# A change to a kernel

A Trainium2 kernel in Tile for eight cores. Each change is traced through the code before it is run; then its result is given, and at the end why.

## The inputs

From the reference program:

~~~python
D_MODEL = 1024
BATCH = 1
SEQ = 512
DEPTH = 2
CTX_LEN = 256
GRID_W = 64
N_MIXERS = 3
N_MOD = 9
MACARON_WEIGHT = 0.5
D_FF = 256 * ((8 * D_MODEL // 3 + 255) // 256)
NORM_EPS = 1e-6
ROPE_THETA = 10000.0
Q_BLOCK = 128
DA_HEAD_DIM = 64
DA_HEADS = D_MODEL // (2 * DA_HEAD_DIM)
DA_WIDTH = DA_HEADS * 2 * DA_HEAD_DIM
HG_KEY = 128
HG_VAL = 128
HG_HEADS = D_MODEL // HG_VAL
HG_KW = HG_HEADS * HG_KEY
HG_VW = HG_HEADS * HG_VAL
HG_CHUNK = 64
GQA_HEAD_DIM = 128
GQA_Q_HEADS = D_MODEL // GQA_HEAD_DIM
GQA_KV_HEADS = GQA_Q_HEADS // 4
GQA_GROUP = GQA_Q_HEADS // GQA_KV_HEADS
GQA_Q_W = GQA_Q_HEADS * GQA_HEAD_DIM
GQA_KV_W = GQA_KV_HEADS * GQA_HEAD_DIM
N_DA = (DEPTH + N_MIXERS - 1) // N_MIXERS
N_HG = (DEPTH + N_MIXERS - 2) // N_MIXERS
N_GQA = (DEPTH + N_MIXERS - 3) // N_MIXERS
kernel_name = "hybrid_interleaved_dit_block"
_drawn_inputs = setup_float32
def setup_float32(seed: int = 0) -> dict:
    key = jax.random.key(0)
    ks = jax.random.split(key, 24)
    def nrm(k, shape, scale):
        return scale * jax.random.normal(k, shape, jnp.float32)
    def gain(k, shape):
        return 1.0 + 0.02 * jax.random.normal(k, shape, jnp.float32)
    return {
        "x": nrm(ks[0], (BATCH, SEQ, D_MODEL), 1.0),
        "c": nrm(ks[1], (BATCH, D_MODEL), 1.0),
        "ctx": nrm(ks[2], (BATCH, CTX_LEN, D_MODEL), 1.0),
        "c_ctx": nrm(ks[3], (D_MODEL,), 1.0),
        "w_mod": nrm(ks[4], (DEPTH, D_MODEL, N_MOD * D_MODEL), 0.5 * D_MODEL ** -0.5),
        "b_mod": nrm(ks[5], (DEPTH, N_MOD * D_MODEL), 0.01),
        "norm_g": gain(ks[6], (DEPTH, 6, D_MODEL)),
        "ffn_w_in": nrm(ks[7], (DEPTH, 2, D_MODEL, 2 * D_FF), D_MODEL ** -0.5),
        "ffn_w_out": nrm(ks[8], (DEPTH, 2, D_FF, D_MODEL), D_FF ** -0.5),
        "da_w_qkv": nrm(ks[9], (N_DA, D_MODEL, 3 * DA_WIDTH), D_MODEL ** -0.5),
        "da_lambda": nrm(ks[10], (N_DA, 4, DA_HEAD_DIM), 0.1),
        "da_subln": gain(ks[11], (N_DA, 2 * DA_HEAD_DIM)),
        "da_w_o": nrm(ks[12], (N_DA, DA_WIDTH, D_MODEL), DA_WIDTH ** -0.5),
        "hg_w_in": nrm(ks[13], (N_HG, D_MODEL, 3 * HG_KW + 2 * HG_VW), D_MODEL ** -0.5),
        "hg_lower_bound": nrm(ks[14], (2, DEPTH, HG_KW), 0.5),
        "hg_norm": gain(ks[15], (N_HG, HG_VAL)),
        "hg_w_o": nrm(ks[16], (N_HG, HG_VW, D_MODEL), HG_VW ** -0.5),
        "gqa_w_qkv": nrm(ks[17], (N_GQA, D_MODEL, GQA_Q_W + 2 * GQA_KV_W), D_MODEL ** -0.5),
        "gqa_q_norm": gain(ks[18], (N_GQA, GQA_HEAD_DIM)),
        "gqa_k_norm": gain(ks[19], (N_GQA, GQA_HEAD_DIM)),
        "gqa_w_o": nrm(ks[20], (N_GQA, GQA_Q_W, D_MODEL), GQA_Q_W ** -0.5),
    }
def setup_float32(seed=0):
    import zlib
    import numpy as np
    out = dict(_drawn_inputs(seed))
    spreads = {}
    factors = {'norm_g': 3.425, 'da_subln': 7.79, 'hg_lower_bound': 5.276, 'hg_norm': 8.0}
    for name, (base, spread) in spreads.items():
        noise = np.random.default_rng([zlib.crc32(name.encode()), seed]).standard_normal(out[name].shape)
        drawn = base * np.exp(spread * noise) if base else spread * noise
        out[name] = jnp.asarray(drawn.astype(out[name].dtype))
    for name, factor in factors.items():
        out[name] = (out[name] * factor).astype(out[name].dtype)
    return out
def setup_inputs():
    return {k: jnp.asarray(v).astype(jnp.bfloat16) for k, v in setup_float32(0).items()}
~~~

## The kernel

This version passes the check below. Parts that the changes do not touch are left out, as marked.

~~~python
import contextlib
import math
import numpy as np
import ml_dtypes
import concourse.bass as bass
from concourse import mybir
BF = mybir.dt.bfloat16
F32 = mybir.dt.float32
HF = mybir.dt.float16
AF = mybir.ActivationFunctionType
OP = mybir.AluOpType
AX = mybir.AxisListType
GROUPS = [list(range(8))]
EPS = 1e-6
D = 1024
FF = 2816
FS = 352
FT = (128, 128, 96)
# ... lines 19 to 24 stand in the diff
    return {
        "ctx": (None, AXES, None),
        "ffn_w_out": (None, None, AXES, None),
# ... lines 28 to 31 left out
def _const_bf16():
# ... lines 33 to 37 left out
    ones_d = np.full((128, 128), 1.0 / D)
# ... lines 39 to 43 left out
    while b < 128:
        same = (s // (2 * b)) == (t // (2 * b))
        diff = ((s // b) % 2) != ((t // b) % 2)
        masks.append(same & diff)
        b *= 2
    cols = [ident, perm, ones_d, ones_h] + [m.astype(np.float64) for m in masks]
    return np.concatenate(cols, axis=1).astype(ml_dtypes.bfloat16)
# ... lines 51 to 61 left out
class Plan:
    LAT = {"P": 0.10, "A": 0.12, "V": 0.10, "G": 0.12, "S": 0.0, "D": 0.0}
    def __init__(self):
        self.free = {e: 0.0 for e in self.LAT}
        self.live = []
# ... lines 67 to 72 stand in the diff
        self.live.append(th)
        self._next(th, None)
        return th[5]
    def fire(self, name, t):
        self.events[name] = t
# ... lines 78 to 81 left out
    def _next(self, th, val):
        try:
            th[3] = th[2].send(val)
            while th[3][0] == "prio":
                th[0] = th[3][1]
                th[3] = th[2].send(None)
        except StopIteration as e:
            th[3] = None
            th[5]["done"] = e.value if e.value is not None else 0.0
            th[4] = "end"
    def run(self):
        while True:
# ... lines 94 to 97 left out
            while moved:
                moved = False
                for th in list(self.live):
                    if th[4] == "end":
                        continue
                    r = th[3]
                    if r[0] == "wait" and r[1] in self.events:
                        self._next(th, self.events[r[1]])
                        moved = True
                    elif r[0] == "join" and r[1]["done"] is not None:
                        self._next(th, r[1]["done"])
                        moved = True
            best = None
            for th in self.live:
                if th[4] == "end":
                    continue
                r = th[3]
                if r[0] == "op":
                    key = (max(self.free[r[1]], r[3]), th[0], r[3])
                elif r[0] == "get":
# ... lines 118 to 120 left out
                    key = (max(sorted(p.values())[r[3] - 1], r[2]), th[0], r[2])
                else:
                    continue
                if best is None or key < best[0]:
                    best = (key, th)
            if best is None:
                live = [t for t in self.live if t[4] != "end"]
                if not live:
                    return
# ... lines 130 to 135 stand in the diff
                self.free[e] = start + r[2]
                self._next(th, start + r[2] + self.LAT[e])
            else:
                p = self.pools[r[1]]
                got = sorted(p, key=lambda k: (max(p[k], start), k))[:r[3]]
                self._next(th, [(i, p.pop(i)) for i in got])
def op(e, cost, *deps):
    return ("op", e, cost, max(deps) if deps else 0.0)
def P(cost, *deps):
    return op("P", cost, *deps)
def A(cost, *deps):
    return op("A", cost, *deps)
def V(cost, *deps):
    return op("V", cost, *deps)
def G(cost, *deps):
    return op("G", cost, *deps)
MC = 0.1313
class K:
# ... lines 154 to 161 left out
    def after(self, inst, dep, why="pace"):
# ... lines 163 to 180 left out
    def banks(self, n, dt=F32, t=0.0):
        got = yield ("get", "ps", t, n)
# ... lines 183 to 186 left out
    def slot(self, shape, dt, name, t=0.0):
        ((i, tr),) = yield ("get", "z", t, 1)
        return i, self.z.tile(shape, dt, name=name, tag=f"z{i}"), tr
    def zfree(self, i, t):
# ... lines 191 to 201 stand in the diff
            with tc.collective(replica_groups=GROUPS, shared_outs=[dst], sems=1, stream=stream) as cc:
                (r,) = cc.sems
                with self.queued():
# ... lines 205 to 211 stand in the diff
        def emit():
            if self.sent is not None:
                tc.hold_ready_signals(GROUPS, self.sent, stream=stream)
            with tc.collective(replica_groups=GROUPS, shared_outs=[dst], shared_ins=[src], sems=1, stream=stream) as cc:
                (r,) = cc.sems
                with self.queued():
# ... lines 218 to 224 stand in the diff
        c = 0.115 + n * 0.00072
        t = yield A(c, t)
        nc.scalar.activation(e, in_, AF.Exp, scale=-1.0)
        t = yield A(c, t)
        nc.scalar.activation(e, e, AF.Ln, bias=1.0)
        t = yield A(c, t)
        nc.scalar.activation(out, e, AF.Exp, scale=-1.0)
        return t
# ... lines 233 to 239 stand in the diff
        nc.scalar.activation(r, ps[:, 0:n], AF.Ln, bias=self.eps[:])
        self.bfree(b, t)
# ... lines 242 to 244 left out
    def stat_x(self, src, c, t):
        nc, tk = self.nc, TK[c]
# ... lines 247 to 252 left out
    def vc(self, c):
        return 0.065 + TK[c] * 8 / 960
    def mul_u(self, src, vec, c, t):
        u = self.w.tile([128, 8, TK[c]], F32, name="u", tag="u" + c, bufs=2)
        t = yield V(self.vc(c), t)
        self.nc.vector.tensor_mul(u[:], src, self.bc(vec, TK[c]))
        self.uu[c] = u
# ... lines 260 to 265 stand in the diff
            r, tr = yield from self.stat_x(x[:], c, t)
            u = self.w.tile([128, 8, tk], F32, name="u", tag="u" + c, bufs=2)
            tu = yield V(self.vc(c), tr)
            nc.vector.tensor_mul(u[:], x[:], self.bcm(r[:], 8))
            tv = yield ("wait", vecname[0])
            Av, Sv = self.vecs[vecname[1]][:, self.cond[c], :], self.vecs[vecname[2]][:, self.cond[c], :]
            t = yield V(self.vc(c), tu, tv)
            nc.vector.tensor_mul(u[:], u[:], self.bc(Av, tk))
        else:
            tv = yield ("wait", vecname[0])
            Av, Sv = self.vecs[vecname[1]][:, self.cond[c], :], self.vecs[vecname[2]][:, self.cond[c], :]
            hu = self.plan.spawn(self.mul_u(x[:], Av, c, max(t, tv)), self.PG)
# ... lines 278 to 283 left out
        t = yield V(self.vc(c), t)
        nc.vector.tensor_add(h[:], u[:], self.bc(Sv, tk))
# ... lines 286 to 294 stand in the diff
        gg = self.vecs[vec][:, self.cond[c], :]
        hu = self.plan.spawn(self.mul_u(y, gg, c, max(t, tv)), self.PG)
# ... lines 297 to 304 left out
    def copy(self, eng, out, in_):
        if eng == "A":
            self.nc.scalar.copy(out, in_)
        else:
            self.nc.vector.tensor_copy(out, in_)
    def out_bank(self, c, g, part, terms, t, fin):
        nc, n = self.nc, 8 * TK[c]
        nd = 512 // n
        b, py, tb = yield from self.bank(t=t)
        for j in range(nd):
# ... lines 315 to 321 stand in the diff
        i_ = py[:].rearrange("p (d s t) -> p d s t", d=nd, s=8)
        if g % 2 == 0:
            t = yield A(0.478, t)
            self.nc.scalar.copy(o, i_)
        else:
            t = yield V(0.598, t)
            self.nc.vector.tensor_copy(o, i_)
        self.bfree(b, t)
        return t
    def out_proj(self, c, terms, t):
        tk = TK[c]
        part = self.w.tile([128, 8, 8, tk], BF, name="part", tag="part" + c)
        fin = []
        for g in range(tk // 8):
            yield from self.out_bank(c, g, part, terms, t, fin)
        for f in fin:
# ... lines 338 to 341 left out
        t = yield from self.reducescatter(red[:], part[:].rearrange("p s d t -> p s (d t)"), c, t)
        return t
    def proj(self, c, ps, lhs, t, tb):
        nc, tk, hall = self.nc, TK[c], self.hall[c]
        for q in range(2):
            te = yield P(4 * 8 * tk / 1950, t, tb)
# ... lines 348 to 350 left out
        return te
    def gate_act(self, pg, sg, e, t):
        t = yield from self.sigmoid(sg, pg, e, t, 384)
        t = yield V(0.465, t)
        self.nc.vector.tensor_mul(sg, sg, pg)
        return t
    def ffn_in_small(self, c, win, hid, t, tw):
# ... lines 358 to 360 left out
        for gu in range(2):
            b, pg, tb = yield from self.bank(t=t)
            banks.append((b, pg))
            for ft in range(3):
                f0 = gu * FS + ft * 128
                tp = yield from self.proj(c, pg[:, ft * 128:ft * 128 + 128], lambda kt: win[:, kt, f0:f0 + 128], t, tb)
# ... lines 367 to 373 stand in the diff
        self.bfree(banks[0][0], tg)
        self.bfree(banks[1][0], t)
# ... lines 376 to 378 left out
    def swiglu(self, b, pg, sz, hid, t):
        nc = self.nc
        z, s, tz = yield from self.slot([128, 512], F32, "sg", t)
        sg, e = s[0:sz, 0:256], s[0:sz, 256:512]
        t = yield from self.sigmoid(sg, pg[0:sz, 0:256], e, max(t, tz), 256)
        t = yield V(0.335, t)
        nc.vector.tensor_mul(sg, sg, pg[0:sz, 0:256])
        t = yield V(0.335, t)
        nc.vector.tensor_mul(hid, sg, pg[0:sz, 256:512])
        self.bfree(b, t)
        self.zfree(z, t)
        return t
    def ffn_in(self, c, win, hid, t, tw):
        hs = []
        for ft, sz in enumerate(FT):
            b, pg, tb = yield from self.bank(t=t)
            for gu in range(2):
# ... lines 396 to 402 stand in the diff
        return t
    def ffn(self, c, key, t):
        tw = yield ("wait", "win" + key)
        win = self.W["win" + key]
        hid = self.w.tile([128, 3, 8 * TK[c]], BF, name="hid", tag="hid" + c)
        if c == "c":
            t = yield from self.ffn_in(c, win, hid, t, tw)
        else:
            t = yield from self.ffn_in_small(c, win, hid, t, tw)
        self.plan.fire("in" + key + c, t)
        tw = yield ("wait", "wout" + key)
        wout = self.W["wout" + key]
        terms = []
        for ft, sz in enumerate(FT):
            terms.append((lambda dt, ft=ft, sz=sz: wout[0:sz, ft, dt * 128:dt * 128 + 128], hid[0:sz, ft, :]))
        t = yield from self.out_proj(c, terms, max(t, tw))
        self.plan.fire("out" + key + c, t)
        return t
    def piece(self, out, in_, nbytes, depth=2):
        t = self.wt[-depth] if len(self.wt) >= depth else 0.0
        t = yield op("D", nbytes / 345e3, t)
# ... lines 424 to 426 left out
        self.wq.append(d)
        self.wt.append(t + 2.2)
        return t + 2.2
    def load_win(self, key, depth=2):
# ... lines 431 to 433 left out
        yield G(0.2)
# ... lines 435 to 441 left out
        self.plan.fire("win" + key, t)
    def load_wout(self, key, depth=2):
        i, j = int(key[0]), int(key[1])
        wo = self.ins["ffn_w_out"][i, j]
        wout = self.w.tile([128, 3, D], BF, name="wout" + key, tag="wout", bufs=2)
# ... lines 447 to 449 left out
        self.plan.fire("wout" + key, t)
    def load_cols(self, name, src, blocks, depth=2):
# ... lines 452 to 457 left out
        self.plan.fire(name, tt)
    def load_mod(self, layer, t0, ntile, depth=2):
        name = f"wm{layer}_{t0}"
        wm = self.w.tile([128, 8, ntile * 128], BF, name=name, tag="wm" if ntile > 2 else "wm0")
        src = self.ins["w_mod"][layer].rearrange("(k p) f -> p k f", p=128)
        nq = 2 if ntile == 2 else 4
        k = 8 // nq
        for q in range(nq):
            t = yield from self.piece(wm[:, q * k:q * k + k, :],
                                      src[:, q * k:q * k + k, bass.ds(self.pid * (ntile * 128) + t0 * 128, ntile * 128)],
                                      ntile * 128 * 128 * k * 2, depth)
        self.W[name] = wm
        self.plan.fire(name, t)
    def weights(self):
# ... lines 472 to 483 left out
        self.plan.fire("rope", t)
        wo0 = w.tile([128, D], BF, name="wo0", tag="wo")
        t = yield from self.piece(wo0[:], ins["da_w_o"][0], 262144)
        self.W["wo0"] = wo0
        self.plan.fire("wo0", t)
        yield from self.load_win("01", 1)
        yield from self.load_wout("01", 1)
        yield ("wait", "mod0b")
        yield from self.load_mod(1, 0, 9, 1)
        for c in "c" + LAT:
            yield ("wait", "out00" + c)
        yield from self.load_win("10", 1)
        yield from self.load_wout("10", 1)
        for c in "c" + LAT:
            yield ("wait", "qkv" + c)
        yield from self.load_cols("whg", ins["hg_w_in"][0], (1, 2, 3, 0, 4), 1)
        for c in "c" + LAT:
            yield ("wait", "da" + c)
        wo1 = w.tile([128, D], BF, name="wo1", tag="wo")
        t = yield from self.piece(wo1[:], ins["hg_w_o"][0], 262144)
        self.W["wo1"] = wo1
        self.plan.fire("wo1", t)
        for c in "c" + LAT:
            yield ("wait", "out01" + c)
        yield from self.load_win("11", 1)
        yield from self.load_wout("11", 1)
    def mod_part(self, layer, t0, ntile, t):
        nc = self.nc
        name = f"wm{layer}_{t0}"
        tw = yield ("wait", name)
        wm = self.W[name]
        b, ps, tb = yield from self.bank(t=max(t, tw))
        for j in range(ntile):
            te = yield P(0.3, t, tw, tb)
# ... lines 518 to 520 left out
        mine = self.w.tile([128, 2 * ntile], F32, name=f"mmine{layer}_{t0}")
        t = yield V(0.09, te)
        nc.vector.tensor_copy(mine[:], ps[:, 0:2 * ntile])
        self.bfree(b, t)
        al = self.w.tile([128, 8, 2 * ntile], F32, name=f"mall{layer}_{t0}")
# ... lines 526 to 531 stand in the diff
        return m, t
    def modvec(self, eng, kind, m, off, layer, gi, name, t):
        nc = self.nc
        a = self.w.tile([128, 2, 8], F32, name=name)
        src = m[:, off:off + 8, :].rearrange("p k c -> p c k")
        g = self.gT[:, (layer * 6 + gi) * 8:(layer * 6 + gi) * 8 + 8]
        t = yield V(0.09, t)
        if kind == "s":
            nc.vector.tensor_copy(a[:], src)
        elif kind == "a":
            nc.vector.scalar_tensor_tensor(a[:], src, 1.0, self.bcm(g, 2), OP.add, OP.mult)
        else:
            nc.vector.scalar_tensor_tensor(a[:], src, kind, self.bcm(g, 2), OP.mult, OP.mult)
        self.vecs[name] = a
        return t
# ... lines 547 to 553 stand in the diff
        o = lambda k: k * 8 - 16
        for k, kind, gi, name in ((2, 0.5, 1, "g00"), (4, "a", 2, "a0m"), (3, "s", 0, "s0m"), (5, 1.0, 3, "g0m"),
# ... lines 556 to 562 stand in the diff
                                  (3, "s", 0, "s1m"), (5, 1.0, 3, "g1m"), (7, "a", 4, "a11"), (6, "s", 0, "s11"),
                                  (8, 0.5, 5, "g11")):
            t = yield from self.modvec("v", kind, m, k * 8, 1, gi, name, t)
        self.plan.fire("mod1", t)
    def transpose_rows(self, rows, n, out, t):
        b, ps, tb = yield from self.bank(BF, t)
        t = yield P(0.1, t, tb)
# ... lines 570 to 574 left out
    def start_cond(self):
# ... lines 576 to 585 left out
        self.plan.fire("scT", t)
    def start_x(self):
        nc, w = self.nc, self.w
        b, xp, tb = yield from self.bank(BF, 4.5)
        t = yield P(0.6, 4.5)
        for k in range(8):
            nc.tensor.transpose(xp[:, k * 96:k * 96 + 96], self.xrow[0:96, k * 128:k * 128 + 128], self.ident[0:96, 0:96])
        for c, o in (("c", 0), ("a", 32), ("b", 48), ("d", 64), ("e", 80)):
            tk = TK[c]
# ... lines 595 to 597 left out
            self.plan.fire("x" + c, t)
# ... lines 599 to 603 left out
    def start_rows(self):
        nc, ins, w = self.nc, self.ins, self.w
        self.grow = w.tile([96, 128], BF, name="grow")
        yield from self.row_dma(2.5, self.grow[:], ins["norm_g"].rearrange("i j (k p) -> (i j k) p", p=128))
        self.brow = w.tile([72, 2, 128], BF, name="brow")
        yield from self.row_dma(4.5, self.brow[:], ins["b_mod"].rearrange("i (k p) -> k i p", p=128))
# ... lines 610 to 617 stand in the diff
        yield from self.row_dma(11.0, self.srow[0:4, :], ins["hg_lower_bound"].rearrange("a b p -> (a b) p"))
        yield from self.row_dma(11.0, self.srow[4:5, :], ins["hg_norm"][:, :])
        yield from self.row_dma(11.0, self.srow[5:6, :], ins["da_subln"][:, :])
# ... lines 621 to 626 stand in the diff
        self.plan.fire("rows", t)
        yield from self.hg_init(t)
    def body(self):
        tc, nc, ins, w = self.tc, self.nc, self.ins, self.w
        plan = self.plan
# ... lines 632 to 634 left out
        self.wq, self.wt, self.W = [], [], {}
        self.x, self.hall, self.red, self.vecs, self.uu = {}, {}, {}, {}, {}
        self.cond = {"c": 1, "a": 0, "b": 0, "d": 0, "e": 0}
        self.V0 = ("mod0", "a00", "s00")
        self.PG, self.PO = 0, 1
# ... lines 640 to 661 left out
        plan.spawn(self.weights(), 9)
        plan.spawn(self.start_cond(), 0)
        plan.spawn(self.start_x(), 1)
        plan.spawn(self.start_rows(), 2)
        plan.spawn(self.modulation(), 1.5)
        self.qT = w.tile([128, 768], HF, name="qT")
        self.kT = w.tile([128, 768], HF, name="kT")
        self.vN = w.tile([128, 6, 128], BF, name="vN")
        self.hgs, self.qg = {}, {}
# ... lines 671 to 677 stand in the diff
        t = yield ("wait", "x" + c)
        t = yield from self.pre_norm(c, self.V0, t)
        t = yield from self.ffn(c, "00", t)
        t = yield from self.post(c, "mod0b", "g00", t)
        t = yield from self.pre_norm(c, ("mod0b", "a0m", "s0m"), t)
        t = yield from self.da_qkv(c, n, t)
        o, t = yield from self.da_attend(c, n, t)
        tw = yield ("wait", "wo0")
        wo = self.W["wo0"]
        t = yield from self.out_proj(c, [(lambda dt: wo[:, dt * 128:dt * 128 + 128], o)], max(t, tw))
        plan.fire("da" + c, t)
        t = yield from self.post(c, "mod0b", "g0m", t)
        t = yield from self.pre_norm(c, ("mod0b", "a01", "s01"), t)
        t = yield from self.ffn(c, "01", t)
        t = yield from self.post(c, "mod0b", "g01", t)
        t = yield from self.pre_norm(c, ("mod1", "a10", "s10"), t)
        t = yield from self.ffn(c, "10", t)
        t = yield from self.post(c, "mod1", "g10", t)
        t = yield from self.pre_norm(c, ("mod1", "a1m", "s1m"), t)
        if c == "c":
            yield from self.hg_ctx(t)
            return
        o, t = yield from self.hg_lat(c, n - 1, t)
        tw = yield ("wait", "wo1")
        wo = self.W["wo1"]
        t = yield from self.out_proj(c, [(lambda dt: wo[:, dt * 128:dt * 128 + 128], o)], max(t, tw))
        t = yield from self.post(c, "mod1", "g1m", t)
        t = yield from self.pre_norm(c, ("mod1", "a11", "s11"), t)
        t = yield from self.ffn(c, "11", t)
        t = yield from self.post(c, "mod1", "g11", t)
        yield from self.finish(c, n - 1, t)
    def finish(self, c, n, t):
        nc, w, tk = self.nc, self.w, TK[c]
# ... lines 711 to 713 left out
        b, ps, tb = yield from self.bank(BF, t)
        t = yield P(0.6, t, tb)
        for k in range(8):
            nc.tensor.transpose(ps[0:tk, k * 128:k * 128 + 128], xb[:, k * tk:k * tk + tk], self.ident)
        z, ob, tz = yield from self.slot([tk, 1024], BF, "ob", t)
        t1 = yield V(0.6, t, tz)
        nc.vector.tensor_copy(ob[:, 0:512], ps[0:tk, 0:512])
        t = yield A(0.5, t)
        nc.scalar.copy(ob[:, 512:1024], ps[0:tk, 512:1024])
        fin = w.tile([tk, 8, 1024], BF, name="fin", tag="wm" if n % 2 == 0 else "win", bufs=1 if n % 2 == 0 else 2)
        t = yield from self.allgather(fin[:], ob[:], c, max(t, t1), 0.0456 * tk)
        nc.sync.dma_start(out=self.outs[0][0, n * 128:n * 128 + 128, :].rearrange("(r t) d -> t r d", t=tk), in_=fin[:])
# ... lines 726 to 745 left out
    def vnat(self, src, nt, outs, t, b):
        nc = self.nc
        z, vT, tz = yield from self.slot([128, 128 * nt], BF, "vT", t)
        t = yield A(0.12 + nt * 0.072, t, tz)
        nc.scalar.copy(vT[:], src)
        if b is not None:
            self.bfree(b, t)
        b, tp, tb = yield from self.bank(BF, t)
        t = yield P(0.07 * nt, t, tb)
        for tt in range(nt):
            nc.tensor.transpose(tp[:, tt * 128:tt * 128 + 128], vT[:, tt * 128:tt * 128 + 128], self.ident)
        self.zfree(z, t)
        t = yield V(0.065 + nt * 0.133, t)
        nc.vector.tensor_copy(outs, tp[:, 0:128 * nt].rearrange("p (a b) -> p a b", a=nt))
        self.bfree(b, t)
        return t
    def vproj(self, c, wt, col, outs, t):
        n = 8 * TK[c]
        b, ps, tb = yield from self.bank(t=t)
        t = yield from self.proj(c, ps[:, 0:n], lambda kt: wt[:, kt, col * 128:col * 128 + 128], t, tb)
        t = yield from self.vnat(ps[:, 0:n], n // 128, outs, t, b)
        return t
    def projs(self, c, wt, cols, t):
        n = 8 * TK[c]
        b, ps, tb = yield from self.bank(t=t)
        for i, col in enumerate(cols):
            t2 = yield from self.proj(c, ps[:, i * n:i * n + n], lambda kt: wt[:, kt, col * 128:col * 128 + 128], t, tb)
        return b, ps, t2
    def da_qkv(self, c, n, t):
        nc = self.nc
        tw = yield ("wait", "wqkv")
        wt = self.W["wqkv"]
        t = max(t, tw)
# ... lines 779 to 792 stand in the diff
            tq = yield A(0.21, tq)
            nc.scalar.copy(raw[:, 128:256], ps[:, 128:256])
            self.bfree(b, tq)
            tr = yield ("wait", "rope")
# ... lines 797 to 801 left out
            tg = yield G(0.6, tq, tz1, tr)
            nc.gpsimd.tensor_mul(t1[:], raw[:].rearrange("p (a b) -> p a b", a=2), self.bcm(C, 2))
            b, pr, tb = yield from self.bank(t=tq)
            tq = yield P(0.14, tq, tb)
            nc.tensor.matmul(pr[:, 0:256], self.perm, raw[:], start=True, stop=True)
            self.zfree(z, max(tq, tg))
            z2, t2, tz2 = yield from self.slot([128, 2, 128], F32, "rt2", tq)
            tq = yield V(0.335, tq, tr, tz2)
# ... lines 810 to 812 left out
            yield V(0.2, tq, tg)
            nc.vector.tensor_add(self.kT[:, o:o + 128], t1[:, 1, :], t2[:, 1, :])
            tq = yield V(0.2, tq, tg)
# ... lines 816 to 818 left out
        tv = yield ("join", hv)
        tq = max(tq, tv)
        self.plan.fire("qkv" + c, tq)
        return tq
    def da_attend(self, c, n, t):
        nc = self.nc
        yield ("wait", "rows")
        if c != "c":
            for s in "c" + LAT:
                ts = yield ("wait", "qkv" + s)
# ... lines 829 to 831 left out
            b, oT, tb = self.oab
            oT = oT[:, (n - 1) * 128:n * 128]
            q0 = 128 + n * 128
        else:
# ... lines 836 to 842 stand in the diff
            t = max(t, th)
        z, sq, tz = yield from self.slot([128, m], BF, "osq", t)
        zr, r, tz2 = yield from self.slot([128, m], F32, "ro", t)
        ts = yield A(0.12 + m * 0.0006, t, tz)
        nc.scalar.activation(sq[:], oT[:, 0:m], AF.Square)
# ... lines 848 to 851 left out
        nc.vector.scalar_tensor_tensor(o[:], oT[:, 0:m], self.sub[:], r[:], OP.mult, OP.mult)
# ... lines 853 to 860 left out
    def da_half(self, m, q0, half, nh, t, out):
        nc, w = self.nc, self.w
        lo, hi = 64 * m, 64 * m + 64
        key = f"{q0}_{m}"
        neg = w.tile([128, 2], F32, name="neg" + key)
        sps = []
        got = yield from self.banks(nh, t=t)
        for b, ps, tb in got:
            h = len(sps)
            tp = yield P(half / 1950, t, tb)
            nc.tensor.matmul(ps[:, 0:half], self.qT[lo:hi, q0:q0 + 128],
                             self.kT[lo:hi, h * half:(h + 1) * half], start=True, stop=True)
            tm = yield V(0.065 + half / 960, tp)
            nc.vector.tensor_reduce(neg[:, h:h + 1], ps[:, 0:half], AX.X, OP.max, negate=True)
            sps.append((b, ps))
        if nh == 2:
            ng = w.tile([128, 1], F32, name="ng" + key)
            tm = yield V(0.07, tm)
            nc.vector.tensor_tensor(ng[:], neg[:, 0:1], neg[:, 1:2], OP.min)
            ng = ng[:]
        else:
            ng = neg[:, 0:1]
        z, p, tz = yield from self.slot([128, 768], BF, "p", tm)
        l = w.tile([128, 2], F32, name="l" + key)
        for h in range(nh):
            te = yield A(0.13 + half * 0.00072, tm, tz)
            b, ps = sps[h]
            nc.scalar.activation(p[:, h * half:(h + 1) * half], ps[:, 0:half], AF.Exp, bias=ng, accum_out=l[:, h:h + 1])
            self.bfree(b, te)
        r = w.tile([128, 1], F32, name="r" + key)
        if nh == 2:
            te = yield V(0.07, te)
            nc.vector.tensor_add(r[:], l[:, 0:1], l[:, 1:2])
            te = yield V(0.07, te)
            nc.vector.reciprocal(r[:], r[:])
        else:
            te = yield V(0.07, te)
            nc.vector.reciprocal(r[:], l[:, 0:1])
        out[m] = (z, p, r, te)
        return te
    def da_unit(self, c, n, q0, oT, t):
        nc = self.nc
        nk = 256 if c == "c" else 768
# ... lines 904 to 910 stand in the diff
        z1, p1, r1, t1 = out[1]
        t1 = yield V(0.345, t1)
        nc.vector.tensor_scalar(p1[:, 0:nk], p1[:, 0:nk], r1[:], self.lamv[:], OP.mult, OP.mult)
        t = yield V(0.75 if nh == 2 else 0.3, t0, t1)
        a = p0
        nc.vector.scalar_tensor_tensor(a[:, 0:nk], p0[:, 0:nk], r0[:], p1[:, 0:nk], OP.mult, OP.subtract)
        self.zfree(z1, t)
        b, tp, tb = yield from self.bank(BF, t)
        t = yield P(nk / 128 * 0.07, t, tb)
        for k in range(nk // 128):
            nc.tensor.transpose(tp[:, k * 128:k * 128 + 128], a[:, k * 128:k * 128 + 128], self.ident)
        self.zfree(z0, t)
        z, aT, tz = yield from self.slot([128, 768], BF, "aT", t)
        t = yield A(0.55 if nh == 2 else 0.25, t, tz)
        nc.scalar.copy(aT[:, 0:nk], tp[:, 0:nk])
        self.bfree(b, t)
        t = yield P(nk / 128 * 0.07, t)
        for k in range(nk // 128):
            nc.tensor.matmul(oT, self.vN[:, k, :], aT[:, k * 128:k * 128 + 128],
                             start=(k == 0), stop=(k == nk // 128 - 1))
        self.zfree(z, t)
        return t
    def hg_init(self, t):
# ... lines 934 to 948 left out
        self.plan.fire("lb", t)
    def hg_gates(self, c, t):
        nc, w = self.nc, self.w
        L = 8 * TK[c]
        PT = L * 3 // 2
        tw = yield ("wait", "whg")
        tl = yield ("wait", "lb")
        t0 = max(t, tw)
# ... lines 957 to 963 stand in the diff
        self.zfree(z2, t)
        T = w.tile([128, 2 * L + 2], F32, name="hf" + c)
# ... lines 966 to 979 left out
        return T, kr, v, hv, t1
    def kr_nat(self, c, kr, name, t):
        nc = self.nc
        L = 8 * TK[c]
        PT, nt = L * 3 // 2, L // 128
        b, tp, tb = yield from self.bank(BF, t)
        t = yield P(0.15 * nt, t, tb)
        for d in range(2):
            for tt in range(nt):
                q = d * nt + tt
                nc.tensor.transpose(tp[:, q * 128:q * 128 + 128], kr[:, d * PT + tt * 128:d * PT + tt * 128 + 128], self.ident)
        o = self.w.tile([128, 2, nt, 128], BF, name=name)
        t = yield A(0.12 + 0.18 * nt, t)
        nc.scalar.copy(o[:], tp[:, 0:L * 2].rearrange("p (a b c) -> p a b c", a=2, b=nt))
# ... lines 994 to 1008 left out
    def level(self, e, which, L, T, x, b, t):
        t = yield (V(0.065 + L / 960, t) if e == "V" else G(0.12 + L * 0.002, t))
# ... lines 1011 to 1014 left out
    def level_T(self, e, c, L, T, b, t):
        nb = L // b
        T2 = self.w.tile([128, nb + 2], F32, name="T2" + c, tag=f"T{c}{b}")
        tv = T[:, 0:2 * nb].rearrange("p (d n h) -> p d n h", d=2, h=2)
        t = yield (V(0.065 + nb / 960, t) if e == "V" else G(0.15 + nb * 0.0021, t))
        eng = self.nc.vector if e == "V" else self.nc.gpsimd
        eng.tensor_mul(T2[:, 0:nb].rearrange("p (d n) -> p d n", d=2), tv[:, :, :, 0], tv[:, :, :, 1])
        return T2, t
    def hg_ctx(self, t):
        nc = self.nc
        T, kr, v, hv, t = yield from self.hg_gates("c", t)
        b = 1
        while b < 256:
            tk = yield from self.level("G", "k", 256, T, kr, b, t)
            if b < 128:
                T, t = yield from self.level_T("G", "c", 256, T, b, t)
            b *= 2
        kn, t = yield from self.kr_nat("c", kr, "knc", tk)
        tv = yield ("join", hv)
        t = max(t, tv)
        self.S = []
        for d in range(2):
            bk, ps, tb = yield from self.bank(t=t)
            t1 = yield P(0.13, t, tb)
# ... lines 1039 to 1044 left out
            self.S.append(S)
        self.plan.fire("Sc", t1)
    def masked(self, c, b, pa, lv, v, oT, t):
        nc = self.nc
        z, at, tz = yield from self.slot([128, 128], BF, "att", t)
        t = yield V(0.2, t, tz)
        nc.vector.tensor_mul(at[:], pa[:, 0:128], self.masks[lv])
        self.bfree(b, t)
        t = yield P(0.07, t)
        nc.tensor.matmul(oT, v[:, 0, :], at[:], start=self.hstart, stop=False, skip_group_check=True)
        self.hstart = False
        self.zfree(z, t)
# ... lines 1057 to 1063 stand in the diff
        q = qg[:, 0:128]
        qf = w.tile([128, 512], BF, name="qf" + c)
        t1 = t
# ... lines 1067 to 1069 left out
        zk, ks, tz = yield from self.slot([128, 128], BF, "hks", t1)
        tk = yield V(0.13, t1, tz)
        nc.vector.tensor_add(ks[:], kr[:, 0:L], kr[:, PT:PT + L])
        tv = yield ("join", hv)
        if not self.ohg:
            self.ohg = yield from self.bank(t=t)
        bo, oT, tb = self.ohg
        oT = oT[:, n * 128:n * 128 + 128]
        b, pa, tb2 = yield from self.bank(t=t)
# ... lines 1079 to 1085 stand in the diff
            b, pa, tb = yield from self.bank(t=t)
            tp = yield P(0.11, t, tb)
            pv = pa[:, 0:128].rearrange("p (n h b) -> p n h b", h=2, b=bb)
            for d in range(2):
                h = 1 if d == 0 else 0
# ... lines 1091 to 1097 stand in the diff
            tq = yield ("join", hq)
            t = max(tk, tq, tt)
            bb *= 2
            lv += 1
        kn, tn = yield from self.kr_nat(c, kr, "kn" + c, t)
        for m in ms:
            tm = yield ("join", m)
            t = max(t, tm)
# ... lines 1106 to 1113 stand in the diff
        z, sq, tz = yield from self.slot([128, 128], BF, "osq", t)
        zr, r, tz2 = yield from self.slot([128, 256], F32, "ro", t)
        ts = yield A(0.2, t, tz)
        nc.scalar.activation(sq[:], oT, AF.Square)
# ... lines 1118 to 1120 left out
        nc.vector.scalar_tensor_tensor(r[:, 128:256], oT, self.hnorm, r[:, 0:128], OP.mult, OP.mult)
# ... lines 1122 to 1129 left out
    def hg_scan(self, d):
        nc = self.nc
        t = yield ("wait", "Sc")
        S = self.S[d]
        order = [0, 1, 2, 3] if d == 0 else [3, 2, 1, 0]
        for i, n in enumerate(order):
            tl = yield ("wait", "lat" + LAT[n])
            T, kn, v, qf, oT = self.hgs[n]
            z, Sb, tz = yield from self.slot([128, 128], BF, "Sb", t)
            ts = yield V(0.14, t, tz)
            nc.vector.tensor_copy(Sb[:], S[:])
            to = yield P(0.07, ts, tl)
            nc.tensor.matmul(oT, Sb[:], qf[:, d * 192:d * 192 + 128], start=False, stop=True, skip_group_check=True)
            self.zfree(z, to)
            self.plan.fire(f"scan{d}{n}", to)
            if i < 3:
                b, ps, tb = yield from self.bank(t=tl)
                tp = yield P(0.07, tl, tb)
                nc.tensor.matmul(ps[:, 0:128], kn[:, d, 0, :], v[:, 0, :], start=True, stop=True)
                S2 = self.w.tile([128, 128], F32, name=f"S{d}{n}")
                t = yield V(0.2, t, tp)
                nc.vector.scalar_tensor_tensor(S2[:], S[:], T[:, d:d + 1], ps[:, 0:128], OP.mult, OP.add)
                self.bfree(b, t)
                S = S2
def kernel(tc, ins, outs):
    K(tc, ins, outs).run()
~~~

## The check

Each version is built for the chip and then run in the instruction-level simulator with its race detector on. The run must end, and the outputs must be finite and agree with the reference within bounds. A version can fail by a data race, a semaphore race, a deadlock, NaN or inf, wrong values, a read of memory that it has not written, or a refusal by the build. The simulator fills memory that was never written with NaN and refuses most reads of bytes that still belong to an earlier tile. Tile gives a tile its slot at its first write; tiles of one tag take their slots in the order in which the code first writes them, while other ready work may be reordered; a deadlock over slots is found when the kernel is built. The race detector takes semaphore waits and drains, with what follows from them, as order. Queue order serves between TensorE's matmuls and transposes, except in the row-tile case below; on another engine it does not order a compute instruction's write after an earlier compute instruction's read, whatever the distance. It also counts as data races, when nothing orders them, two engines on one PSUM bank and 32-partition quadrant, reads included; two matmuls from different row tiles of one tiling mode into one bank and quadrant; and two Pool instructions in which different Q7 cores both read or both write the same 16 partitions, the cores being counted from each operand's start partition. A wait on an engine's compute instruction covers its earlier compute instructions. Most reads of SBUF or PSUM bytes last written under another tensor's name are refused, padding included.

## Change 1, to the kernel above

~~~diff
--- before.py
+++ after.py
@@ -19,6 +19,8 @@
 LAM_INIT = 0.8 - 0.6 * math.exp(0.0)
 NZ = 12
 LAT = "abde"
+PR = {"glue": 0.5, "c": 4, "a": 4, "b": 4, "d": 4, "e": 4, "lev": 5, "mask": 6, "att": 3.2, "vp": 3.8, "scan": 2, "m1": 7,
+      "copy": 1, "silu": 1.1, "vda": 3}
 TK = {"c": 32, "a": 16, "b": 16, "d": 16, "e": 16}
 AXES = ("core_a", "core_b", "hbm")
 def input_shard_spec():
@@ -67,6 +69,7 @@
         self.events = {}
         self.pools = {}
         self.note = []
+        self.cols = {}
     def spawn(self, gen, prio):
         th = [prio, len(self.live), gen, None, None]
         th.append({"done": None})
@@ -130,6 +133,11 @@
                 raise RuntimeError("plan stuck: " + repr([t[3] for t in live]) + repr(self.pools))
             (start, *_), th = best
             r = th[3]
+            if r[0] == "op" and r[1] == "P":
+                k = int(start / 3.413)
+                if self.cols.get(k - 1, 0) < 3060:
+                    r = (r[0], r[1], r[2] * 1.62, r[3])
+                self.cols[k] = self.cols.get(k, 0) + th[3][2] * 1950
             if r[0] == "op":
                 e = r[1]
                 self.note.append((start, r[2], e, th[0], getattr(th[2], "__name__", "")))
@@ -191,11 +199,16 @@
         self.plan.release("z", i, t)
     def queued(self):
         return self.tc.issue_after(self.sent) if self.sent is not None else contextlib.nullcontext()
-    def exchange(self, t, cost, emit, land):
-        t = yield G(0.7, t)
+    def exchange(self, t, cost, emit, barrier):
+        if barrier:
+            t = yield G(0.1, t)
+            t = yield op("D", 0.02, t)
+            t = yield G(0.3, t + 0.4)
+        else:
+            t = yield G(0.1, t)
         emit()
         t = yield op("D", cost, t + 0.35)
-        return t + land
+        return t + (0.45 if barrier else 0.8)
     def allgather(self, dst, src, stream, t, cost):
         tc = self.tc
         def emit():
@@ -205,7 +218,7 @@
                     inc = cc.remote_dma_broadcast_einops(dst, src, remote_sem=r, repeat="R p f -> S p R f")
                 self.sent = cc.triggers[-1].ins
                 cc.wait_inc(r, inc, acquire=[dst])
-        t = yield from self.exchange(t, cost, emit, 1.6)
+        t = yield from self.exchange(t, cost, emit, False)
         return t
     def reducescatter(self, dst, src, stream, t):
         tc = self.tc
@@ -218,7 +231,7 @@
                     inc = cc.remote_dma_broadcast_einops(dst, src, remote_sem=r, reduce="R p S f -> S p f", op=OP.add)
                 self.sent = cc.triggers[-1].ins
                 cc.wait_inc(r, inc, acquire=[dst], acquire_for_writing=[src])
-        t = yield from self.exchange(t, 0.091 * TK[stream], emit, 2.0)
+        t = yield from self.exchange(t, 0.091 * TK[stream], emit, True)
         return t
     def sigmoid(self, out, in_, e, t, n):
         nc = self.nc
@@ -233,7 +246,7 @@
     def rstd(self, parts, n, ones, r, t):
         nc = self.nc
         b, ps, tb = yield from self.bank(t=t)
-        t = yield P(len(parts) * max(0.05, n / 1950), t, tb)
+        t = yield P(len(parts) * max(0.025, n / 1950), t, tb)
         for i, s in enumerate(parts):
             nc.tensor.matmul(ps[:, 0:n], ones, s, start=(i == 0), stop=(i == len(parts) - 1))
         t = yield A(0.17 + n * 0.0007, t)
@@ -260,6 +273,7 @@
         return t
     def pre_norm(self, c, vecname, t):
         nc, tk = self.nc, TK[c]
+        yield ("prio", PR["glue"])
         x = self.x[c]
         first = vecname is self.V0
         if first:
@@ -286,9 +300,11 @@
         hall = self.w.tile([128, 8, 8 * tk], HF, name="hall", tag="hall" + c)
         t = yield from self.allgather(hall[:], h[:].rearrange("p k t -> p (k t)"), c, t, 0.0456 * tk)
         self.hall[c] = hall
+        yield ("prio", PR[c])
         return t
     def post(self, c, ev, vec, t):
         nc = self.nc
+        yield ("prio", PR["glue"])
         y = self.red[c][:].rearrange("p (k t) -> p k t", k=8)
         x = self.x[c]
         tv = yield ("wait", ev)
@@ -315,7 +331,7 @@
             te = yield P(len(terms) * n / 1950, t, tb)
             for i, (lf, rhs) in enumerate(terms):
                 nc.tensor.matmul(py[:, j * n:j * n + n], lf(nd * g + j), rhs, start=(i == 0), stop=(i == len(terms) - 1))
-        fin.append(self.plan.spawn(self.out_copy(c, b, py, part, g, te), self.PO))
+        fin.append(self.plan.spawn(self.out_copy(c, b, py, part, g, te), PR["copy"]))
     def out_copy(self, c, b, py, part, g, t):
         nd = 64 // TK[c]
         o = part[:, :, nd * g:nd * g + nd, :].rearrange("p s d t -> p d s t")
@@ -367,7 +383,7 @@
             if gu == 0:
                 z, s, tz = yield from self.slot([128, 384], F32, "sg", t)
                 z2, e, tz2 = yield from self.slot([128, 384], F32, "sge", t)
-                hg = self.plan.spawn(self.gate_act(pg[:, 0:384], s[:], e[:], max(tp, tz, tz2)), self.PO)
+                hg = self.plan.spawn(self.gate_act(pg[:, 0:384], s[:], e[:], max(tp, tz, tz2)), PR["silu"])
         tg = yield ("join", hg)
         t = yield V(0.465, tg, tp)
         nc.vector.tensor_mul(hid[:].rearrange("p a b -> p (a b)"), s[:], banks[1][1][:, 0:384])
@@ -396,7 +412,7 @@
                 f0 = gu * FS + ft * 128
                 tp = yield from self.proj(c, pg[0:sz, gu * 256:gu * 256 + 256],
                                           lambda kt: win[:, kt, f0:f0 + sz], max(t, tw), tb)
-            hs.append(self.plan.spawn(self.swiglu(b, pg, sz, hid[0:sz, ft, :], tp), self.PO))
+            hs.append(self.plan.spawn(self.swiglu(b, pg, sz, hid[0:sz, ft, :], tp), PR["silu"]))
         for h in hs:
             th = yield ("join", h)
             t = max(t, th)
@@ -526,6 +542,8 @@
         t = yield from self.allgather(al[:], mine[:], "m", t, 0.3)
         m = self.w.tile([128, 8 * ntile, 2], F32, name=f"m{layer}_{t0}")
         nt = 8 * ntile
+        tb = yield ("wait", f"bT{layer}")
+        t = max(t, tb)
         t = yield V(0.07 + 2 * nt * 0.00104, t)
         nc.vector.tensor_add(m[:], al[:].rearrange("p r (j c) -> p (r j) c", c=2),
                              self.bc(self.bT[:, layer * 72 + t0:layer * 72 + t0 + nt], 2))
@@ -547,7 +565,8 @@
     def modulation(self):
         t = yield ("wait", "scT")
         m, t = yield from self.mod_part(0, 0, 2, t)
-        yield from self.modvec("v", "a", m, 8, 0, 0, "a00", t)
+        tg = yield ("wait", "gT")
+        yield from self.modvec("v", "a", m, 8, 0, 0, "a00", max(t, tg))
         t = yield from self.modvec("v", "s", m, 0, 0, 0, "s00", t)
         self.plan.fire("mod0", t)
         m, t = yield from self.mod_part(0, 16, 7, t)
@@ -556,7 +575,7 @@
                                   (7, "a", 4, "a01"), (6, "s", 0, "s01"), (8, 0.5, 5, "g01")):
             t = yield from self.modvec("v", kind, m, o(k), 0, gi, name, t)
         self.plan.fire("mod0b", t)
-        yield ("prio", 7)
+        yield ("prio", PR["m1"])
         m, t = yield from self.mod_part(1, 0, 9, t)
         yield ("prio", 1.5)
         for k, kind, gi, name in ((1, "a", 0, "a10"), (0, "s", 0, "s10"), (2, 0.5, 1, "g10"), (4, "a", 2, "a1m"),
@@ -610,8 +629,10 @@
         self.plan.spawn(self.late_rows(), 2)
         self.bT = w.tile([128, 144], F32, name="bT")
         t = yield from self.transpose_rows(self.brow[:, 0, :], 72, self.bT[:, 0:72], 6.9)
+        self.plan.fire("bT0", t)
         self.gT = w.tile([128, 96], F32, name="gT")
         t = yield from self.transpose_rows(self.grow, 96, self.gT[:], 6.0)
+        self.plan.fire("gT", t)
     def late_rows(self):
         nc, ins, w = self.nc, self.ins, self.w
         self.srow = w.tile([6, 128], BF, name="srow")
@@ -621,6 +642,7 @@
         self.lp = w.tile([128, 4, 64], BF, name="lp")
         yield from self.row_dma(11.0, self.lp[:], ins["da_lambda"][0].partition_broadcast(128))
         t = yield from self.transpose_rows(self.brow[:, 1, :], 72, self.bT[:, 72:144], 16.0)
+        self.plan.fire("bT1", t)
         self.sT = w.tile([128, 6], F32, name="sT")
         t = yield from self.transpose_rows(self.srow, 6, self.sT[:], 16.0)
         yield from self.lam(t)
@@ -671,7 +693,7 @@
         self.sent = None
         self.oab, self.odone, self.ohg, self.hdone, self.hstart = None, 0, None, 0, True
         for n, c in enumerate("c" + LAT):
-            plan.spawn(self.stream(c, n), 4)
+            plan.spawn(self.stream(c, n), PR[c])
         plan.run()
     def stream(self, c, n):
         plan = self.plan
@@ -779,14 +801,14 @@
         nt = 8 * TK[c]
         b, ps, tq = yield from self.projs(c, wt, (0, 1), t)
         if c == "c":
-            hv = self.plan.spawn(self.vproj(c, wt, 2, self.vN[:, 0:2, :], t), 3)
+            hv = self.plan.spawn(self.vproj(c, wt, 2, self.vN[:, 0:2, :], t), PR["vda"])
             tq1 = yield A(0.29, tq)
             nc.scalar.mul(self.qT[:, 0:256], ps[:, 0:256], 0.125)
             tq = yield V(0.335, tq)
             nc.vector.tensor_copy(self.kT[:, 0:256], ps[:, 256:512])
             self.bfree(b, max(tq, tq1))
         else:
-            hv = self.plan.spawn(self.vproj(c, wt, 2, self.vN[:, n + 1:n + 2, :], t), 3)
+            hv = self.plan.spawn(self.vproj(c, wt, 2, self.vN[:, n + 1:n + 2, :], t), PR["vda"])
             z, raw, tz = yield from self.slot([128, 256], HF, "qkraw", tq)
             tq = yield A(0.21, tq, tz)
             nc.scalar.mul(raw[:, 0:128], ps[:, 0:128], 0.125)
@@ -836,7 +858,7 @@
             b, oT, tb = yield from self.bank(t=t)
             q0 = 0
         m = 8 * TK[c]
-        hs = [self.plan.spawn(self.da_unit(c, n, q0 + qt * 128, oT[:, qt * 128:qt * 128 + 128], t), 3.2 + 0.1 * n + 0.05 * qt)
+        hs = [self.plan.spawn(self.da_unit(c, n, q0 + qt * 128, oT[:, qt * 128:qt * 128 + 128], t), PR["att"] + 0.1 * n + 0.05 * qt)
               for qt in range(m // 128)]
         for h in hs:
             th = yield ("join", h)
@@ -904,7 +926,7 @@
         half = nk if nk <= 512 else nk // 2
         nh = nk // half
         out = {}
-        hs = [self.plan.spawn(self.da_half(m, q0, half, nh, t, out), 3.2 + 0.1 * n + 0.01 * m) for m in range(2)]
+        hs = [self.plan.spawn(self.da_half(m, q0, half, nh, t, out), PR["att"] + 0.1 * n + 0.01 * m) for m in range(2)]
         for h in hs:
             yield ("join", h)
         z0, p0, r0, t0 = out[0]
@@ -957,7 +979,7 @@
         wt = self.W["whg"]
         b, ps, t = yield from self.projs(c, wt, (0, 1) if c == "c" else (0, 1, 3, 4), t0)
         v = w.tile([128, L // 128, 128], BF, name="hv" + c)
-        hv = self.plan.spawn(self.vproj(c, wt, 2, v[:], t0), 3.8)
+        hv = self.plan.spawn(self.vproj(c, wt, 2, v[:], t0), PR["vp"])
         z, s, tz = yield from self.slot([128, 512], F32, "hsg", t)
         z2, e, tz2 = yield from self.slot([128, 512], F32, "hse", t)
         t = yield from self.sigmoid(s[:], ps[:], e[:], max(t, tz, tz2), 512)
@@ -1057,7 +1079,7 @@
         return t
     def hg_lat(self, c, n, t):
         nc, w = self.nc, self.w
-        prio = 3.0 + 0.1 * n
+        prio = PR["lev"] + 0.01 * n
         L, PT = 128, 192
         T, kr, v, hv, t = yield from self.hg_gates(c, t)
         qg = self.qg[c]
@@ -1079,7 +1101,7 @@
         tp = yield P(0.07, tk, tb2)
         nc.tensor.matmul(pa[:, 0:128], ks[:], q, start=True, stop=True)
         self.zfree(zk, tp)
-        ms = [self.plan.spawn(self.masked(c, b, pa, 0, v, oT, max(tp, tv, tb)), prio + 0.05)]
+        ms = [self.plan.spawn(self.masked(c, b, pa, 0, v, oT, max(tp, tv, tb)), PR["mask"] + 0.01 * n)]
         bb, lv = 1, 1
         t = max(t, t1)
         while bb < 128:
@@ -1091,7 +1113,7 @@
                 o = d * PT
                 qv = qf[:, o:o + 128].rearrange("p (n h b) -> p n h b", h=2, b=bb)
                 nc.tensor.matmul(pv[:, :, h, :], kr[:, o:o + 128], qv[:, :, h, :], start=True, stop=True, skip_group_check=True)
-            ms.append(self.plan.spawn(self.masked(c, b, pa, lv, v, oT, tp), prio + 0.05))
+            ms.append(self.plan.spawn(self.masked(c, b, pa, lv, v, oT, tp), PR["mask"] + 0.01 * n))
             hq = self.plan.spawn(self.level("G", "q", L, T, qf, bb, tp), prio)
             tk = yield from self.level("V", "k", L, T, kr, bb, tp)
             T, tt = yield from self.level_T("V", c, L, T, bb, t)
@@ -1106,8 +1128,8 @@
         self.hgs[n] = (T, kn, v, qf, oT)
         self.plan.fire("lat" + c, max(t, tn))
         if n == 0:
-            self.plan.spawn(self.hg_scan(0), 2.0)
-            self.plan.spawn(self.hg_scan(1), 2.1)
+            self.plan.spawn(self.hg_scan(0), PR["scan"])
+            self.plan.spawn(self.hg_scan(1), PR["scan"])
         t0 = yield ("wait", f"scan0{n}")
         t1 = yield ("wait", f"scan1{n}")
         t = max(t0, t1)
~~~

### Trace

**Step 1. The hunks in order.**
- `PR` is a new module dictionary of priorities.
- `self.cols = {}` is new in `Plan.__init__`. `run` now stretches the planned cost of a "P" op by 1.62 when the previous 3.413 window held fewer than 3060 columns.
- `exchange` takes `barrier` in place of `land`. It yields one G op, or G, D, G, before `emit()`. `allgather` passes False and `reducescatter` passes True.
- `rstd` changes a planned cost.
- `pre_norm` and `post` yield `("prio", PR["glue"])`, and `pre_norm` ends with `("prio", PR[c])`.
- The spawns of `out_copy`, `gate_act`, `swiglu`, `vproj`, `da_unit`, `da_half`, `level`, `masked`, `hg_scan` and `stream`, and the "m1" priority, now read from `PR`.
- `mod_part` waits for `bT{layer}` and `modulation` waits for `gT`. `bT0`, `gT` and `bT1` are fired in `start_rows` and `late_rows`.
No tile shape, tag, operand, PSUM layout or collective argument changes.

**Step 2. Is the new code in `run` sound Python?** For a "P" op, `r` is `("op","P",cost,dep)`. The rebuilt tuple keeps four fields, so `r[2]` is the stretched cost and `self.free[e] = start + r[2]` works. For start 5.0, `k` is 1; `cols.get(0,0)` is whatever window 0 collected; `cols[1]` grows by `th[3][2] * 1950`, and `th[3]` is still the old request because `_next` runs later. On the first trip `k` is 0 and `get(-1,0)` gives 0, so the cost is stretched. Only planned times move.

**Step 3. Do all names exist?** The keys used are glue, c, a, b, d, e, copy, silu, m1, vda, att, vp, lev, mask and scan, and each is in `PR`. `stream` runs over "c" + "abde", so `PR[c]` always resolves. The two visible callers of `exchange` both pass a boolean, and `op("D", 0.02, t)` names an engine present in `LAT`.

**Step 4. The "prio" requests.** `_next` holds `while th[3][0] == "prio":`, which sets `th[0]` and sends None, inside the `try`. A stream reaching `pre_norm` is therefore advanced to its next real request. After `post` it stays at 0.5 until `pre_norm` restores 4, and `finish` runs at 0.5. Nothing depends on the number except choice order.

**Step 5. Can a new wait never be met?** `start_rows` writes `bT[:, 0:72]`, fires `bT0`, writes `gT` and fires `gT`. `late_rows` writes `bT[:, 72:144]` and fires `bT1`. `mod_part(0,...)` waits for `bT0` and `mod_part(1,...)` for `bT1`. At its wait `mod_part` has already called `self.bfree(b, t)`, so it holds no bank that the transposes need. `late_rows` is spawned one line before `self.bT` is assigned; its first `row_dma` calls yield, and the assignment follows without a yield, so the attribute exists. These waits make the add, and the first `modvec`, be traced after the transposed rows are written. Tile records a read after write only in traced order, so the hunk tightens correctness.

**Step 6. Can the extra yields in `exchange` let the source be overwritten?** Between G, D and G another thread may emit. The source `part` belongs to tag "part" + c, written again only by the same stream's next `out_proj`, and that stream is suspended here. In `allgather`, `h` is likewise the stream's own. `emit()` itself has no yield, so `self.sent` passes from one trigger to the next unbroken. The plan is one deterministic program for all eight cores, so the collective order agrees among them.

**Step 7. Can lower priorities exhaust banks or z slots for ever?** In `hg_lat` each level takes a bank and hands it to `masked`, now priority 6 (3.05 to 3.35 before). Streams at 4 can use up the bank pool. A pending `masked` then needs one z slot of `NZ = 12` and two ops, and asks for no further bank. Which threads hold z while wanting a bank? Per latent, "hks" before `pa`, and "vT" in `vnat`: 2 × 4 = 8 at most, leaving four slots. The visible part of `hg_gates` asks for no bank between "hsg"/"hse" and the sigmoid; the rest is left out. The attention phase has 4 latents × 2 plus 2 context units × 2 = 12 "p" slots. With all 12 granted, every half proceeds to its exps and frees its score banks, so `da_unit` finds a bank; both "p" slots are returned before "aT" is asked for. No printed cycle closes.

**Step 8. Does changed order break shared tags?** `load_win("10")` waits for all `out00`, "11" for all `out01`, `whg` for all `qkv`, and `wo1` for all `da`; these are events, not priorities. `fin` for odd n shares tag "win" with two buffers. The scans need every latent's `lat` event, so all uses of `win10` have been traced before any stream finishes. Could the second odd `fin` precede a use of `win11`? It can also take the first odd `fin`'s slot, and the streams finish near each other after a long tail, so nothing printed forces a cycle.

**Step 9. The accumulation bank of the scan.** `masked` uses `start=self.hstart`, then clears the flag with no yield in between, so exactly one matmul, the first traced, clears the bank. The Trainium skill says a first-flag matmul clears the written bits of the whole 2 KiB bank, while later ones into clear columns overwrite. Latents use disjoint 128-column strips, and PSUM writes of TensorE land in issue order. Lower mask priority changes which latent comes first, not this rule. Scan matmuls follow `lat`, fired after each mask is joined. Equal priority for both scans is harmless, as `S{d}{n}` names differ.

**Step 10. Is `if not self.ohg:` a window?** Two streams could both see None while one waits for a bank, giving two banks and only one start. The get carries the stream's early `t`, hence a small key, so with a bank in the pool it is served almost at once; the streams are staggered by their exchanges. The text predates the change, but only the planned order closes it, not a lock. A residual risk remains.

**Step 11. Weighing.** The edit concerns planner costs and priorities plus three guards against an early read. The riskiest access is the `tensor_add` from `self.bT`, closed by `yield ("wait", f"bT{layer}")`. The remaining doubts are the `ohg` window and slot order under the new plan, neither of them certain on the printed lines. A pass is forecast.

Verdict before the run: it passes the check (chance of passing: 86 in 100).

### Result

The version passed the check.

## Why change 1 passed

A near version read memory that it had not written, or went out of bounds:

~~~text
concourse.bass_interp.WorkerFailure: Worker process crashed during simulation: 1 (exit code 1), 2 (exit code 1), 4 (exit code 1), 5 (exit code 1), 6 (exit code 1), 7 (exit code 1), 8 (exit code 1)
Worker 1 raised RuntimeError: Attempt to read data for sbuf tensor bT_168 (id: 24) accessed memory that's uninitialized
(The other workers' errors are in this exception's `raised`, and on stderr.)
~~~

From that version to this one:

~~~diff
--- before.py
+++ after.py
@@ -543,4 +543,6 @@
         m = self.w.tile([128, 8 * ntile, 2], F32, name=f"m{layer}_{t0}")
         nt = 8 * ntile
+        tb = yield ("wait", f"bT{layer}")
+        t = max(t, tb)
         t = yield V(0.07 + 2 * nt * 0.00104, t)
         nc.vector.tensor_add(m[:], al[:].rearrange("p r (j c) -> p (r j) c", c=2),
@@ -628,4 +630,5 @@
         self.bT = w.tile([128, 144], F32, name="bT")
         t = yield from self.transpose_rows(self.brow[:, 0, :], 72, self.bT[:, 0:72], 6.9)
+        self.plan.fire("bT0", t)
         self.gT = w.tile([128, 96], F32, name="gT")
         t = yield from self.transpose_rows(self.grow, 96, self.gT[:], 6.0)
@@ -640,4 +643,5 @@
         yield from self.row_dma(11.0, self.lp[:], ins["da_lambda"][0].partition_broadcast(128))
         t = yield from self.transpose_rows(self.brow[:, 1, :], 72, self.bT[:, 72:144], 16.0)
+        self.plan.fire("bT1", t)
         self.sT = w.tile([128, 6], F32, name="sT")
         t = yield from self.transpose_rows(self.srow, 6, self.sT[:], 16.0)
~~~

The place most easily broken is the read of `self.bT` in `mod_part`. Tile records a read after write from the order in which the code issues instructions, and here the planner chooses that order by planned times and priorities. `start_rows` and `late_rows` write `bT` through `transpose_rows`. Apart from the bT waits, the only printed tie from `modulation` to them is the `gT` wait, which the near version has too. It comes after the add of the first `mod_part` and does not cover the layer-1 half that `late_rows` writes.

The near version lacks only the wait `tb = yield ("wait", f"bT{layer}")` with `t = max(t, tb)`, and the two fires `bT0` and `bT1`. Its run stopped with "sbuf tensor bT_168 ... accessed memory that's uninitialized". The only printed read of `self.bT` is the `tensor_add` into `m[:]`, and the added wait stands before it, so the add had been issued before the write that fills its columns. The message names neither the instruction nor the half of `bT`.

The kernel before the change had no such wait either. There the longer planned cost of the allgather probably kept the add late enough: `yield G(0.7, t)` and a landing of 1.6, against `G(0.1, t)` and 0.8 now. The planned order itself is not printed. The shorter plan can make the add eligible before the transposes, which start from 6.9 and 16.0. In the passing version each fire follows its `transpose_rows` call, so the add is issued after its writer and Tile can order the two. The rule comes from the code and the message.

On a chip. No chip run of this version is shown, and a pass in the simulator leaves that open.

The trace in hindsight. Step 5 decided it: it names the missing order between the `bT` writes and the add, and the wait that supplies it. Step 7 is false in "2 × 4 = 8 at most, leaving four slots": the count leaves out other holders of a z slot that want a bank. `hg_ctx` also calls `hg_gates`, which spawns `vproj`, so four "hks" and five "vT" already make nine. `ffn_in_small` keeps "sg" and "sge" while it asks for its second bank, and `da_qkv` keeps "qkraw" while it asks for the bank of `pr`. Eight is therefore no upper bound against `NZ = 12`. Step 7 also left part of `hg_gates` unseen, step 5 relied on the left-out body of `row_dma`, and step 10's early serving of the bank get was a guess. The pass settles, for this planned order, the doubts over z slots, the `fin` slots and the `if not self.ohg:` window.

To carry over. When planned costs or priorities change in a kernel whose issue order comes from a planner, check for each tile shared between threads that an event, not a planned time, puts its write before its first read.
